# A change to a kernel

A Trainium2 kernel in Tile. Each change is traced through the code before it is run; then its result is given, and at the end why.

## The inputs

From the reference program:

~~~python
D_MODEL = 1024
BATCH = 1
SEQ = 1024
DEPTH = 1
HEAD_DIM = D_MODEL // 16
CONV_HEADS = 6
POOL_GROUPS = 4
SGU_HEADS = 6
CONV_W = CONV_HEADS * HEAD_DIM
POOL_W = POOL_GROUPS * HEAD_DIM
SGU_W = SGU_HEADS * HEAD_DIM
D_MIX = CONV_W + POOL_W + SGU_W
D_IN = 3 * CONV_W + POOL_W + 2 * SGU_W
CONV_K = 3
POOL_WINDOWS = (2, 4, 8, 16)
CHUNK = 128
N_EXPERTS = 32
N_GROUPS = 4
EXPERTS_PER_GROUP = N_EXPERTS // N_GROUPS
TOP_K = 2
D_FF = D_MODEL // 2
ROW_BLOCK = 128
ADA_CHUNKS = 6
DEEPNORM_ALPHA = (2 * DEPTH) ** 0.25
DEEPNORM_BETA = (8 * DEPTH) ** -0.25
LN_EPS = 1e-5
kernel_name = "hybrid_conv_pool_sgu_grouped_moe_deepnorm"
_drawn_inputs = setup_inputs
def setup_inputs(seed: int = 0) -> dict:
    key = jax.random.key(seed)
    ks = jax.random.split(key, 24)
    f32 = jnp.float32
    nrm = lambda k, shape, sc: jax.random.normal(k, shape, f32) * sc
    L, D = DEPTH, D_MODEL
    return {
        "x": nrm(ks[0], (BATCH, SEQ, D), 1.0),
        "c": nrm(ks[1], (BATCH, D), 1.0),
        "w_ada": nrm(ks[2], (L, D, ADA_CHUNKS * D), 0.5 * D ** -0.5),
        "b_ada": nrm(ks[3], (L, ADA_CHUNKS * D), 0.01),
        "w_in": nrm(ks[4], (L, D, D_IN), D ** -0.5),
        "conv_w": nrm(ks[5], (L, CONV_K, CONV_W), CONV_K ** -0.5),
        "conv_b": nrm(ks[6], (L, CONV_W), 0.01),
        "pool_w": nrm(ks[7], (L, POOL_GROUPS, HEAD_DIM, HEAD_DIM), HEAD_DIM ** -0.5),
        "pool_scale": 1.0 + nrm(ks[8], (L, POOL_W), 0.1),
        "sgu_ln_g": 1.0 + nrm(ks[9], (L, SGU_W), 0.01),
        "sgu_ln_b": nrm(ks[10], (L, SGU_W), 0.01),
        "sgu_w": nrm(ks[11], (L, SGU_HEADS, CHUNK, CHUNK), CHUNK ** -0.5),
        "sgu_b": 1.0 + nrm(ks[12], (L, SGU_HEADS, CHUNK), 0.01),
        "w_out": nrm(ks[13], (L, D_MIX, D), DEEPNORM_BETA * D_MIX ** -0.5),
        "ln1_g": 1.0 + nrm(ks[14], (L, D), 0.01),
        "ln1_b": nrm(ks[15], (L, D), 0.01),
        "w_router": nrm(ks[16], (D, N_EXPERTS), D ** -0.5),
        "b_router": nrm(ks[17], (N_EXPERTS,), 0.01),
        "w_gate": nrm(ks[18], (L, N_EXPERTS, D, D_FF), D ** -0.5),
        "w_up": nrm(ks[19], (L, N_EXPERTS, D, D_FF), D ** -0.5),
        "w_down": nrm(ks[20], (L, N_EXPERTS, D_FF, D), DEEPNORM_BETA * D_FF ** -0.5),
        "ln2_g": 1.0 + nrm(ks[21], (L, D), 0.01),
        "ln2_b": nrm(ks[22], (L, D), 0.01),
    }
def setup_inputs(seed=0):
    import zlib
    import numpy as np
    out = dict(_drawn_inputs(seed))
    spreads = {}
    factors = {'b_ada': 3.76,
     'conv_b': 23.793,
     'pool_scale': 6.601,
     'sgu_ln_g': 23.529,
     'sgu_ln_b': 37.513,
     'sgu_b': 25.058,
     'ln1_g': 4.267,
     'ln1_b': 4.443,
     'b_router': 5.821,
     'ln2_g': 170.983,
     'ln2_b': 172.814}
    for name, (base, spread) in spreads.items():
        noise = np.random.default_rng([zlib.crc32(name.encode()), seed]).standard_normal(out[name].shape)
        drawn = base * np.exp(spread * noise) if base else spread * noise
        out[name] = __import__('jax').numpy.asarray(drawn.astype(out[name].dtype))
    for name, factor in factors.items():
        out[name] = (out[name] * factor).astype(out[name].dtype)
    return out
~~~

## The kernel

This version passes the check below. Parts that the changes do not touch are left out, as marked.

~~~python
from contextlib import ExitStack
import concourse.bass as bass
import concourse.tile as tile
from concourse import mybir
from concourse._compat import with_exitstack
F32 = mybir.dt.float32
F32R = mybir.dt.float32r
BF = mybir.dt.bfloat16
I32 = mybir.dt.int32
U32 = mybir.dt.uint32
AF = mybir.ActivationFunctionType
OP = mybir.AluOpType
AX = mybir.AxisListType
PSUM = bass.MemoryType.PSUM
DRAM = bass.MemoryType.DRAM
P = 128
D = 1024
S = 1024
NT = S // P
KD = D // P
HD = 64
CW = 6 * HD
PW = 4 * HD
SW = 6 * HD
WINS = (2, 4, 8, 16)
NE = 32
NG = 4
EPG = NE // NG
FF = 512
KF = FF // P
ALPHA = 2.0 ** 0.25
EPS = 1e-5
NOTOK = 1 << 16
NOID = 2048
NR = 18
AHEAD, FADE = 8, 12
LAST = 2, 2, 3, 0
@with_exitstack
def hybrid_trunk(ctx: ExitStack, tc: tile.TileContext, x, c, w_ada, b_ada, w_in, conv_w, conv_b,
                 pool_w, pool_scale, sgu_ln_g, sgu_ln_b, sgu_w, sgu_b, w_out, ln1_g, ln1_b,
                 w_router, b_router, w_gate, w_up, w_down, ln2_g, ln2_b, out):
    nc = tc.nc
    x = x[0]
    out = out[0]
    w_ada, b_ada, w_in, conv_w, conv_b = w_ada[0], b_ada[0], w_in[0], conv_w[0], conv_b[0]
    pool_w, pool_scale, sgu_w, sgu_b = pool_w[0], pool_scale[0], sgu_w[0], sgu_b[0]
    w_out, w_gate, w_up, w_down = w_out[0], w_gate[0], w_up[0], w_down[0]
    const = ctx.enter_context(tc.tile_pool(name="const", bufs=1))
    rp = ctx.enter_context(tc.tile_pool(name="rp", bufs=NR))
    qp = ctx.enter_context(tc.tile_pool(name="qp", bufs=12))
    sm = ctx.enter_context(tc.tile_pool(name="sm", bufs=2))
    zps = ctx.enter_context(tc.tile_pool(name="zps", bufs=3, space=PSUM))
    tps = ctx.enter_context(tc.tile_pool(name="tps", bufs=2, space=PSUM))
    dram = ctx.enter_context(tc.tile_pool(name="dram", bufs=1, space=DRAM))
    ctx.enter_context(tc.manual_schedule())
    def rt(shape, name, dt=F32):
        return rp.tile(shape, dt, tag="r", name=name)
    def qt(shape, name, dt=F32):
        return qp.tile(shape, dt, tag="q", name=name)
    def small(shape, name, dt=F32, bufs=2):
        return sm.tile(shape, dt, name=name, tag=name, bufs=bufs)
    def zp(name):
        return zps.tile([P, 2, 512], F32, tag="z", name=name)
    def tp(name):
        return tps.tile([P, 512], F32, tag="t", name=name)
    def flat(ps):
        return ps.rearrange("p a b -> p (a b)")
    def bcast(v, n):
        return bass.AP(tensor=v.tensor, offset=v.offset, ap=[[0, P], [1, n]])
    crow = qt([KD, P], "crow")
    nc.scalar.dma_start(crow, c.rearrange("o (k p) -> (o k) p", p=P))
    rows = qt([30, P], "rows")
    def load_rows():
        for r0, v in ((0, b_ada[0:2 * D].rearrange("(b p) -> b p", p=P)), (16, conv_w.rearrange("j (b p) -> (j b) p", p=P)),
                      (25, conv_b.rearrange("(b p) -> b p", p=P)), (28, pool_scale.rearrange("(b p) -> b p", p=P))):
            nc.scalar.dma_start(rows[r0:r0 + v.shape[0]], v)
    load_rows()
    jp = qt([P, P], "jp", I32)
    nc.gpsimd.iota(jp, pattern=[[1, P]], base=0, channel_multiplier=-1)
    ident = const.tile([P, P], F32, name="ident")
    nc.vector.tensor_scalar(ident, jp, 0.0, None, op0=OP.is_equal)
    upper = const.tile([P, P], BF, name="upper")
    nc.vector.tensor_scalar(upper, jp, 0.0, None, op0=OP.is_ge)
    before = const.tile([P, P], BF, name="before")
    nc.vector.tensor_scalar(before, jp, 0.0, None, op0=OP.is_gt)
    ones = const.tile([P, P], F32, name="ones")
    nc.vector.memset(ones, 1.0)
    ones_b = const.tile([P, P], BF, name="ones_b")
    nc.vector.memset(ones_b, 1.0)
    tid = const.tile([P, NT], I32, name="tid")
    nc.gpsimd.iota(tid, pattern=[[P, NT]], base=0, channel_multiplier=1)
    eid = const.tile([P, NE], F32, name="eid")
    nc.gpsimd.iota(eid, pattern=[[1, NE]], base=0, channel_multiplier=0,
                   allow_small_or_imprecise_dtypes=True)
    gkey = const.tile([P, NG], F32, name="gkey")
    nc.gpsimd.iota(gkey, pattern=[[-1, NG]], base=NG, channel_multiplier=0,
                   allow_small_or_imprecise_dtypes=True)
    rcnt = const.tile([P, 2, 16], F32, name="rcnt")
    cnt = qt([P, 16], "cnt")
    nc.gpsimd.iota(cnt, pattern=[[1, 16]], base=1, channel_multiplier=0,
                   allow_small_or_imprecise_dtypes=True)
    for g, win in enumerate(WINS):
        h0 = HD * (g % 2)
        nc.vector.tensor_scalar(rcnt[h0:h0 + HD, g // 2], cnt[h0:h0 + HD], float(win), None, op0=OP.min)
    nc.vector.reciprocal(rcnt, rcnt)
    warm = const.tile([1, 1], F32, name="warm")
    eps = const.tile([P, 1], F32, name="eps")
    nc.vector.memset(eps, EPS)
    ct_ps = tp("ct_ps")
    nc.tensor.transpose(ct_ps[:, :KD], crow, ident[:KD, :KD])
    cact = const.tile([P, KD], F32, name="cact")
    nc.scalar.activation(cact, ct_ps[:, :KD], AF.Silu)
    par = const.tile([P, 30], F32, name="par")
    def turn_rows():
        ps = tp("pt_ps")
        nc.tensor.transpose(ps[:, :30], rows, ident[:30, :30])
        nc.vector.tensor_copy(par, ps[:, :30])
        nc.vector.tensor_scalar(par[:, KD:2 * KD], par[:, KD:2 * KD], 1.0, None, op0=OP.add)
    pw = const.tile([P, 2, P], F32, name="pw")
    nc.gpsimd.memset(pw, 0.0)
    wr = const.tile([P, KD, NE], F32, name="wr")
    br = const.tile([P, NE], F32, name="br")
    sgu = rt([P, 15, P], "sgu")
    wst, bs, lnv = sgu[:, 0:6], sgu[:, 6:9], sgu[:, 9:15].rearrange("p (i a) b -> p i (a b)", i=2)
    def load_params():
        sw_raw = qt([P, 6, P], "sw_raw")
        nc.sync.dma_start(sw_raw, sgu_w.rearrange("h t s -> t h s"))
        for g in range(4):
            h0 = HD * (g % 2)
            nc.sync.dma_start(pw[h0:h0 + HD, g // 2, h0:h0 + HD], pool_w[g])
        for h in range(2):
            nc.sync.dma_start(bs[h * HD:(h + 1) * HD],
# ... lines 133 to 137 left out
        nc.sync.dma_start(br, bcast(b_router, NE))
        return sw_raw
    def turn_ws(sw_raw, g):
        ps = tp("ws_ps")
        for j in range(3):
            nc.tensor.transpose(ps[:, j * P:(j + 1) * P], sw_raw[:, 3 * g + j], ident)
        nc.vector.tensor_mul(wst[:, 3 * g:3 * g + 3], ps[:, :3 * P].rearrange("p (h t) -> p h t", t=P),
                             upper[:, None, :].to_broadcast([P, 3, P]))
    table = dram.tile([S * NE, 2], I32, name="table")
    hrow = dram.tile([S, D], F32, name="hrow")
    acc_d = dram.tile([S, D], F32, name="acc_d")
    def clear_table():
        fill = qt([P, S * NE // P, 2], "fill", I32)
        nc.gpsimd.memset(fill[:, :, 0], NOTOK)
        nc.gpsimd.memset(fill[:, :, 1], 0)
        nc.gpsimd.dma_start(table.rearrange("(p j) w -> p (j w)", p=P), fill.rearrange("p j w -> p (j w)"))
    QC = D // 4
    cond = const.tile([P, 2, KD], F32, name="cond")
    xq, wq, ada_w = [], [], []
    def load_ada(g):
        for i in range(2):
            w = rt([P, 2, 4, QC], "ada_w")
            for h in range(2):
                c0 = h * D + g * QC
                nc.sync.dma_start(w[:, h], w_ada[4 * i * P:(4 * i + 4) * P, c0:c0 + QC].rearrange(
                    "(k p) c -> p k c", p=P))
            ada_w.append(w)
    def load_xq(g, half):
        if half == 0:
            xq.append(rt([P, 2, 4, QC], "x_q"))
        nc.sync.dma_start(xq[g][:, half], x[half * 512:half * 512 + 512, g * QC:(g + 1) * QC].rearrange(
            "(a p) c -> p a c", p=P))
    def load_wq(g):
        w = qt([P, 2, 3 * P], "w_q")
        nc.sync.dma_start(w, w_in[g * QC:(g + 1) * QC, V0:V0 + SW].rearrange("(k p) n -> p k n", p=P))
        wq.append(w)
    def make_cond(g):
        acc = qt([P, 2, QC], "acc0")
        for k in range(KD):
            w = ada_w[2 * g + k // 4][:, :, k % 4]
            if k == 0:
                nc.vector.tensor_scalar(acc, w, cact[:, 0:1], None, op0=OP.mult)
            else:
                nc.vector.scalar_tensor_tensor(acc, w, cact[:, k:k + 1], acc, op0=OP.mult, op1=OP.add)
            yield
        if g == 0:
            turn_rows()
        ps = tp("cs_ps")
        for h in range(2):
            for j in range(2):
                nc.tensor.transpose(ps[:, (2 * h + j) * P:(2 * h + j + 1) * P], acc[:, h, j * P:(j + 1) * P], ident)
        o = cond[:, :, 2 * g:2 * g + 2]
        nc.vector.tensor_reduce(o, ps.rearrange("p (h j q) -> p h j q", h=2, q=P), axis=AX.X, op=OP.add)
        nc.vector.tensor_add(o, o, par[:, 0:2 * KD].rearrange("p (h k) -> p h k", h=2)[:, :, 2 * g:2 * g + 2])
        yield
# ... lines 193 to 196 left out
    order += [("p", b, P0 + b * P) for b in range(2)] + [("u", b, U0 + b * P) for b in range(3)]
    nb = len(order)
    def load_in(i):
        w = qt([P, KD, P], "w_in")
        c0 = order[i][2]
        nc.sync.dma_start(w, w_in[:, c0:c0 + P].rearrange("(k p) n -> p k n", p=P))
        return w
    def split_in(w):
        wh = qt([P, KD, P], "w_hi", F32R)
        nc.scalar.activation(wh, w, AF.Copy)
        wl = qt([P, KD, P], "w_lo", F32R)
        nc.vector.tensor_sub(wl, w, wh.bitcast(F32))
        return wh, wl
    load_ada(0)
    load_xq(0, 0)
    load_wq(0)
    load_xq(0, 1)
    def load_quarter(g):
        load_ada(g)
        load_wq(g)
        load_xq(g, 0)
        load_xq(g, 1)
# ... lines 219 to 222 left out
    for i in range(4):
        hh.append(rt([P, 2, S], f"hh{i}", F32R))
        hl.append(rt([P, 2, S], f"hl{i}", F32R))
    def make_h(half, k):
        ps = tp("xt_ps")
        for j in range(4):
            nc.tensor.transpose(ps[:, j * P:(j + 1) * P], xq[k // 2][:, half, j, k % 2 * P:(k % 2 + 1) * P], ident)
        hf = qt([P, 512], "hf")
        nc.scalar.activation(hf, ps, AF.Identity, scale=cond[:, 1, k:k + 1], bias=cond[:, 0, k:k + 1])
        o = (slice(None), k % 2, slice(half * 512, half * 512 + 512))
        nc.scalar.activation(hh[k // 2][o], hf, AF.Copy)
        nc.gpsimd.tensor_tensor(hl[k // 2][o], hf, hh[k // 2][o].bitcast(F32), op=OP.subtract)
    def z_part(wh, wl, ps, k, h):
        rhh = hh[k // 2][:, k % 2, h * 512:(h + 1) * 512]
        rhl = hl[k // 2][:, k % 2, h * 512:(h + 1) * 512]
        nc.tensor.matmul(ps[:, h], wh, rhh, start=k == 0, stop=False)
        nc.tensor.matmul(ps[:, h], wh, rhl, start=False, stop=False)
        nc.tensor.matmul(ps[:, h], wl, rhh, start=False, stop=k == KD - 1)
    y = []
    def put_y(b, write):
        if not y:
            y.extend(rt([P, KD, 2 * P], f"y{i}") for i in range(4))
        for i in range(4):
            write(y[i][:, b], slice(2 * i * P, (2 * i + 2) * P))
    gc_sb, gb_sb, pool_in, mixed = {}, {}, {}, {}
    def conv(b, ps):
        pr = qt([P, S], "prod")
        nc.vector.tensor_mul(pr, ps, gc_sb[b])
        acc = qt([P, S], "conv")
        nc.scalar.activation(acc, pr, AF.Identity, scale=par[:, 22 + b:23 + b], bias=par[:, 25 + b:26 + b])
        for lag in (1, 2):
            q = 22 + b - 3 * lag
            nc.vector.scalar_tensor_tensor(acc[:, lag:], pr[:, :S - lag], par[:, q:q + 1], acc[:, lag:],
                                           op0=OP.mult, op1=OP.add)
        put_y(b, lambda o, sl: nc.vector.tensor_mul(o, acc[:, sl], gb_sb[b][:, sl]))
    def pool(b, ps):
        p0 = qt([P, S], "pool0")
        nc.scalar.activation(p0, ps, AF.Copy)
        means = qt([P, S], "poolm")
        cur, width = p0, 1
        while width < WINS[2 * b + 1]:
            nxt = qt([P, S], "poolw")
            nc.vector.tensor_add(nxt[:, width:], cur[:, width:], cur[:, :S - width])
            nc.scalar.activation(nxt[:, :width], cur[:, :width], AF.Copy)
            cur, width = nxt, 2 * width
            for g in (2 * b, 2 * b + 1):
                if WINS[g] == width:
                    sl = slice(HD * (g % 2), HD * (g % 2) + HD)
                    nc.vector.scalar_tensor_tensor(means[sl], cur[sl], 1.0 / width, p0[sl],
                                                   op0=OP.mult, op1=OP.subtract)
                    nc.vector.tensor_mul(means[sl, :width], cur[sl, :width], rcnt[sl, b, :width])
                    nc.vector.tensor_sub(means[sl, :width], means[sl, :width], p0[sl, :width])
        pool_in[b] = means
    def pool_mix(b):
        ps = zp("pm_ps")
        for h in range(2):
            nc.tensor.matmul(ps[:, h], pw[:, b], pool_in[b][:, h * 512:(h + 1) * 512], start=True, stop=True)
        put_y(3 + b, lambda o, sl: nc.scalar.activation(o, flat(ps)[:, sl], AF.Copy, scale=par[:, 28 + b:29 + b]))
    vt, vn = {}, []
    v_mv = const.tile([P, NT, 2], F32, name="v_mv")
    def v_turn(t):
        ps = tp("v_ps")[:, :SW]
        for b in range(3):
            nc.tensor.transpose(ps[:, b * P:(b + 1) * P], vt[b][:, t * P:(t + 1) * P], ident)
        if t % 4 == 0:
            vn.append(rt([P, 4, SW], f"vn{t // 4}"))
        st = small([P, 6], "v_st")
        nc.vector.bn_stats(st, ps)
        nc.vector.bn_aggr(v_mv[:, t], st)
        nc.scalar.activation(vn[t // 4][:, t % 4], ps, AF.Copy)
    def v_norm(g):
        r = v_mv[:, 4 * g:4 * g + 4, 1]
        nc.scalar.activation(r, r, AF.Sqrt, bias=eps)
        nc.vector.reciprocal(r, r)
        for j in range(4):
            o, mv = vn[g][:, j], v_mv[:, 4 * g + j]
            nc.vector.tensor_scalar(o, o, mv[:, 0:1], mv[:, 1:2], op0=OP.subtract, op1=OP.mult)
        for i, op in enumerate((OP.mult, OP.add)):
            nc.gpsimd.tensor_tensor(vn[g], vn[g], lnv[:, i:i + 1].to_broadcast([P, 4, SW]), op=op)
    def sgu_mix(j):
        ps = zp("mix_ps")
        for n in range(NT):
            for h in range(2):
                hd = 2 * j + h
                nc.tensor.matmul(ps[h * HD:(h + 1) * HD, n // 4, (n % 4) * P:(n % 4 + 1) * P],
                                 vn[n // 4][:, n % 4, hd * HD:(hd + 1) * HD], wst[:, hd], start=True, stop=True)
        mixed[j] = qt([P, S], "mix")
        nc.vector.tensor_add(mixed[j].rearrange("p (n t) -> p n t", t=P), flat(ps).rearrange("p (n t) -> p n t", t=P),
                             bs[:, j:j + 1, :].to_broadcast([P, NT, P]))
    g2row = const.tile([P, D], F32, name="g2row")
    later = {}
    def ada_rows(acc, i):
        ps = zp("ada_ps")
        for h in range(2):
            nc.tensor.matmul(ps[:, h], ones, acc[:, i * D + h * 512:i * D + (h + 1) * 512], start=True, stop=True)
        return flat(ps)
    def rest_of_ada():
        w = {}
        def load(i):
            if i < 2 * KD:
                j, k = 1 + i // KD, i % KD
                w[i] = rt([P, 2 * D], "ada_w")
                nc.sync.dma_start(w[i], w_ada[k * P:(k + 1) * P, j * 2 * D:(j + 1) * 2 * D])
        def begin(j):
            later[j] = rt([P, 2 * D], "ada_acc")
            nc.gpsimd.memset(later[j], 0.0)
            nc.gpsimd.dma_start(later[j][0:1], b_ada[None, j * 2 * D:(j + 1) * 2 * D])
        begin(1)
        load(0)
        load(1)
        yield
        for i in range(2 * KD):
            if i == KD:
                yield "rows"
                begin(2)
            a = later[1 + i // KD]
            nc.vector.scalar_tensor_tensor(a, w.pop(i), cact[:, i % KD:i % KD + 1], a, op0=OP.mult, op1=OP.add)
            load(i + 2)
            yield
    def rows_first():
        later["g1"] = qt([P, D], "g1row")
        nc.scalar.activation(later["g1"], ada_rows(later[1], 0), AF.Copy)
        later["sh2"] = qt([P, D], "sh2")
        nc.scalar.activation(later["sh2"], ada_rows(later[1], 1), AF.Copy)
    def load_ln1():
        ln1 = later["ln1"] = rt([P, 2, D], "ln1")
        nc.gpsimd.dma_start(ln1[:, 0], bcast(ln1_g[0], D))
        nc.gpsimd.dma_start(ln1[:, 1], bcast(ln1_b[0], D))
    def rows_second():
        ln1 = later["ln1"]
        mod = later["mod"] = rt([P, 2, D], "mod")
        ps = ada_rows(later[2], 0)
        for h in range(2):
            nc.vector.scalar_tensor_tensor(mod[:, h], ps, 1.0, ln1[:, h], op0=OP.add, op1=OP.mult)
        nc.gpsimd.tensor_tensor(mod[:, 1], mod[:, 1], later["sh2"], op=OP.add)
        nc.scalar.activation(g2row, ada_rows(later[2], 1), AF.Copy)
        nc.scalar.activation(ln1, ln1, AF.Copy, scale=ALPHA)
    def finish(i, ps):
        kind, b, _ = order[i]
        if kind in ("gc", "gb", "v"):
            t = qt([P, S], kind)
            nc.scalar.activation(t, flat(ps), AF.Copy)
            {"gc": gc_sb, "gb": gb_sb, "v": vt}[kind][b] = t
        elif kind == "xc":
            conv(b, flat(ps))
        elif kind == "p":
            pool(b, flat(ps))
        else:
            put_y(5 + b, lambda o, sl: nc.vector.tensor_mul(o, flat(ps)[:, sl], mixed[b][:, sl]))
    ysp = {}
    def split_y(t, k0=0, k1=KD):
        if k0 == 0:
            ysp[t] = qt([P, KD, P], "y_hi", F32R), qt([P, KD, P], "y_lo", F32R)
        hi, lo = (v[:, k0:k1] for v in ysp[t])
        v = y[t // 2][:, k0:k1, t % 2 * P:(t % 2 + 1) * P]
        nc.scalar.activation(hi, v, AF.Copy)
        nc.vector.tensor_sub(lo, v, hi.bitcast(F32))
    woh, wol, wo_raw = [], [], []
    def load_wo(i):
        h, k = divmod(i, 4)
        w = qt([P, 2, 512], "wo_raw")
        nc.sync.dma_start(w, w_out[2 * k * P:(2 * k + 2) * P, h * 512:(h + 1) * 512].rearrange("(k p) n -> p k n", p=P))
        nc.gpsimd.tensor_tensor(w, w, later["g1"][:, None, h * 512:(h + 1) * 512].to_broadcast([P, 2, 512]), op=OP.mult)
        wo_raw.append(w)
    def split_wo(i):
        if i % 2 == 0:
            woh.append(rt([P, 4, 512], "woh", F32R))
            wol.append(rt([P, 4, 512], "wol", F32R))
        sl = slice(i % 2 * 2, i % 2 * 2 + 2)
        nc.scalar.activation(woh[-1][:, sl], wo_raw[i], AF.Copy)
        nc.vector.tensor_sub(wol[-1][:, sl], wo_raw[i], woh[-1][:, sl].bitcast(F32))
    zs3 = [zp("z_ps") for _ in range(3)]
    steps = [(h, k) for g in range(4) for h in range(2) for k in (2 * g, 2 * g + 1)]
    wq_split = {}
    def split_wq(g):
        hi, lo = qt([P, 2, 3 * P], "wq_hi", F32R), qt([P, 2, 3 * P], "wq_lo", F32R)
        nc.scalar.activation(hi, wq[g], AF.Copy)
        nc.vector.tensor_sub(lo, wq[g], hi.bitcast(F32))
        wq_split[g] = hi, lo
    def first_blocks(s):
        h, k = steps[s]
        hi, lo = wq_split[k // 2]
        for i in range(3):
            z_part(hi[:, k % 2, i * P:(i + 1) * P], lo[:, k % 2, i * P:(i + 1) * P], zs3[i], k, h)
    ada_steps = rest_of_ada()
    for _ in make_cond(0):
        pass
    load_quarter(3)
    split_wq(0)
    ahead = make_cond(1)
    for s in range(16):
        g, j = divmod(s, 4)
        make_h(*steps[s])
        for _ in range(2):
            next(ahead, None)
        if s:
            first_blocks(s - 1)
        if j == 2:
            for _ in ahead:
                pass
            if g < 3:
                split_wq(g + 1)
            if g < 2:
                ahead = make_cond(g + 2)
    raw[3] = load_in(3)
    raw[4] = load_in(4)
    first_blocks(15)
    sw_raw = load_params()
    next(ada_steps)
    split[3] = split_in(raw.pop(3))
    for i in range(3):
        finish(i, zs3[i])
    split[4] = split_in(raw.pop(4))
    raw[5] = load_in(5)
    clear_table()
    between = {(3, k): [lambda t=k: v_turn(t)] for k in range(KD)}
    between[4, 1] = [lambda: turn_ws(sw_raw, 0)]
    between[4, 4] = [lambda: turn_ws(sw_raw, 1)]
    for b in range(2):
        between[nb - 3 + b, 3] = [lambda b=b: pool_mix(b)]
    between[nb - 2, 5] = [rows_second]
    for k in range(6):
        between.setdefault((nb - 1, k | 1), []).append(lambda k=k: split_wo(k))
    between[nb - 1, 5].append(lambda: split_y(0, 0, KD - 1))
    rows_due = None
    for i in range(3, nb):
        kind, b, _ = order[i]
        if i + 3 < nb:
            raw[i + 3] = load_in(i + 3)
        if i >= nb - 2:
            for k in range(4):
                load_wo(4 * (i - nb + 2) + k)
        if i == nb - 4:
            load_ln1()
        if kind == "u":
            sgu_mix(b)
        ps = zp("z_ps")
        for k in range(KD):
            for h in range(2):
                z_part(split[i][0][:, k], split[i][1][:, k], ps, k, h)
            for f in between.get((i, k), ()):
                f()
        del split[i]
        finish(i, ps)
        if i + 2 < nb:
            split[i + 2] = split_in(raw.pop(i + 2))
        if i in (3, 4):
            v_norm(i - 3)
        if rows_due == i:
            rows_first()
        for _ in range(2):
            if rows_due is None or i > rows_due:
                if next(ada_steps, None) == "rows":
                    rows_due = i + 1
                    break
    split_y(0, KD - 1, KD)
    for k in range(6, KD):
        split_wo(k)
    xres = {}
    def load_x(i):
        xres[i] = rt([P, 2, D], "x_res")
        nc.sync.dma_start(xres[i], x[2 * i * P:(2 * i + 2) * P].rearrange("(a p) d -> p a d", p=P))
    FIXED, DOUBLE = 4, 6
    perm = const.tile([P, NE], I32, name="perm")
    place_of = {}
    def expert(n):
        if n not in place_of:
            place_of[n] = bass.ds(nc.sync.value_load(perm[0:1, n:n + 1], min_val=0, max_val=NE - 1), 1)
        return place_of[n]
    chunks = []
    for n in range(NE + 1):
        if n < NE:
            chunks += [(w_gate, n, 0), (w_up, n, 0), (w_gate, n, 1), (w_up, n, 1)]
        if n:
            chunks += [(w_down, n - 1, 0), (w_down, n - 1, 1)]
    loaded = []
    over = {}
    def any_chunk(w, h, parts):
        t = parts[0]
        a = w.shape[1] // P // 2
        nc.gpsimd.indirect_dma_start(
            out=t, out_offset=None, in_=w.rearrange("e (p h a) n -> (e p h) (a n)", p=P, h=2, a=a),
            in_offset=bass.IndirectOffsetOnAxis(ap=over["w"][:, h:h + 1], axis=0))
        return split_tile(*parts)
    def load_chunk(queue=nc.sync):
        i = len(loaded)
        if i == len(chunks):
            return
        w, n, h = chunks[i]
        at = w[n:n + 1] if n < FIXED else w[expert(n)]
        t = rt([P, 2048], "w_raw")
        ld = queue.dma_start(t, at.rearrange("o (p a) n -> p (o a n)", p=P)[:, h * 2048:(h + 1) * 2048])
        if flow.gone:
            tc.add_manual_dep(ld.ins, flow.last.ins.name, mybir.DependencyInfo(
                mybir.DependencyClass.Sync, mybir.DependencyReason.DATA), reason="a short queue of loads")
        loaded.append(t)
    def split_tile(w, wh=None, wl=None, later=False):
        if wh is None:
            wh = rt([P, 2048], "wh", F32R)
        nc.scalar.activation(wh, w, AF.Copy)
        if wl is None:
            wl = rt([P, 2048], "wl", F32R)
        def rest():
            nc.vector.tensor_sub(wl, w, wh.bitcast(F32))
        if later:
            return (wh, wl), rest
        rest()
        return wh, wl
    hrows, hts, bases = {}, {}, {}
    def project(t, ps, steps):
        hi, lo = ysp[t]
        for k, h in steps:
            wh, wl = (w[2 * h + k // 4][:, k % 4] for w in (woh, wol))
            nc.tensor.matmul(ps[:, h], hi[:, k], wh, start=k == 0, stop=False)
            nc.tensor.matmul(ps[:, h], hi[:, k], wl, start=False, stop=False)
            nc.tensor.matmul(ps[:, h], lo[:, k], wh, start=False, stop=k == KD - 1)
    def residual(t, ps):
        z = qt([P, D], "z1")
        st = small([P, 2, 6], "n1_st")
        for h in range(2):
            o = slice(h * 512, (h + 1) * 512)
            nc.vector.scalar_tensor_tensor(z[:, o], xres[t // 2][:, t % 2, o], ALPHA, ps[:, h], op0=OP.mult, op1=OP.add)
            nc.vector.bn_stats(st[:, h], z[:, o])
        mv = small([P, 2], "n1_mv")
        nc.vector.bn_aggr(mv, st)
        rs = small([P, 2], "n1_rs")
        nc.scalar.activation(rs[:, 0:1], mv[:, 1:2], AF.Sqrt, bias=eps)
        mod = later["mod"]
        h = qt([P, KD, P], "h2")
        nc.vector.scalar_tensor_tensor(h.rearrange("q k p -> q p k"), z.rearrange("q (p k) -> q p k", k=KD), mv[:, 0:1],
                                       mod[:, 0].rearrange("q (p k) -> q p k", k=KD), op0=OP.subtract, op1=OP.mult)
        nc.vector.reciprocal(rs[:, 0:1], rs[:, 0:1])
        for g in range(2):
            o = h[:, 4 * g:4 * g + 4].rearrange("q k p -> q p k")
            nc.vector.scalar_tensor_tensor(o, o, rs[:, 0:1], mod[:, 1].rearrange("q (p k) -> q p k", k=KD)[
                :, :, 4 * g:4 * g + 4], op0=OP.mult, op1=OP.add)
        hrows[t] = h
        nc.gpsimd.dma_start(hrow[t * P:(t + 1) * P], h.rearrange("q k p -> q (k p)"))
        nc.vector.scalar_tensor_tensor(rs[:, 1:2], mv[:, 0:1], -1.0, rs[:, 0:1], op0=OP.mult, op1=OP.mult)
        bases[t] = z, rs
    def load_table(func):
        nc.scalar.activation(warm, eps[0:1], func)
    def norm_base(t):
        z, rs = bases[t]
        nc.scalar.activation(z, z, AF.Identity, scale=rs[:, 0:1], bias=rs[:, 1:2])
    def store_base(t):
        (xn, _), ln1 = bases.pop(t), later["ln1"]
        nc.gpsimd.tensor_tensor(xn, xn, ln1[:, 0], op=OP.mult)
        nc.gpsimd.tensor_tensor(xn, xn, ln1[:, 1], op=OP.add)
        nc.gpsimd.dma_start(acc_d[t * P:(t + 1) * P], xn)
    seen = const.tile([P, NE], BF, name="seen")
    nc.gpsimd.memset(seen, 0.0)
    spacer = const.tile([1, 1], F32, name="spacer")
    picks, places, logits, scatters = {}, {}, {}, []
    ids = const.tile([P, NE], I32, name="ids")
    tabf = const.tile([P, NE], F32, name="tabf")
    nc.gpsimd.memset(tabf, float(NOID))
    slot = const.tile([P, P], BF, name="slot")
    nc.gpsimd.iota(slot, pattern=[[1, P]], base=0, channel_multiplier=0, allow_small_or_imprecise_dtypes=True)
    tpart = const.tile([P, NT, 2], F32, name="tpart")
    nc.gpsimd.iota(tpart[:, :, 0], pattern=[[0, NT]], base=-P, channel_multiplier=1,
                   allow_small_or_imprecise_dtypes=True)
    nc.gpsimd.iota(tpart[:, :, 1], pattern=[[P, NT]], base=P - NOID, channel_multiplier=0,
                   allow_small_or_imprecise_dtypes=True)
    GROUPS = [(0, 1), (2, 3), (4, 5), (6, 7)]
    GROUP_OF = {t: g for g in GROUPS for t in g}
    def route_turn(t):
        h = hrows.pop(t)
        ht = qt([P, KD, P], "h2t")
        for g in range(2):
            ps = tp("h2t_ps")
            for j in range(4):
                nc.tensor.transpose(ps[:, j * P:(j + 1) * P], h[:, 4 * g + j], ident)
            nc.scalar.activation(ht[:, 4 * g:4 * g + 4], ps.rearrange("p (a b) -> p a b", b=P), AF.Copy)
        hts[t] = ht
    def route_logits(t):
        ht = hts.pop(t)
        ps = tp("lg_ps")[:, :NE]
        for k in range(KD):
            nc.tensor.matmul(ps, ht[:, k], wr[:, k], start=k == 0, stop=k == KD - 1)
        g = GROUP_OF[t]
        if t == g[0]:
            logits[g] = small([P, 2, NE], "lg", bufs=1)
        nc.vector.tensor_add(logits[g][:, t - g[0]], ps, br)
    def route_pick(g):
# ... lines 608 to 610 left out
        def wide(v, k):
            return v.to_broadcast([P, n, k])
        nc.vector.tensor_reduce(m[:, 0], lg, axis=AX.X, op=OP.max)
        nc.vector.tensor_tensor(lg, lg, wide(m[:, 0][:, :, None], NE), op=OP.subtract)
# ... lines 615 to 617 left out
        nc.vector.tensor_copy(pay[:, :n, :, 0], tid[:, g[0]:g[0] + n, None].to_broadcast([P, n, 2]))
        nc.vector.tensor_reduce(m[:, 1], pr, axis=AX.X, op=OP.add)
        nc.vector.reciprocal(m[:, 1], m[:, 1])
        nc.vector.tensor_tensor(pr, pr, wide(m[:, 1][:, :, None], NE), op=OP.mult)
# ... lines 622 to 657 left out
    def route_place(g):
        n = len(g)
        oh, ef, mask, pay, who = picks.pop(g)
        ps = tp("pos_ps")[:, :2 * NE].rearrange("p (n e) -> p n e", e=NE)[:, :n]
        for j in range(n):
            earlier = [mask[:, i] for i in range(j)] + ([seen] if g[0] else [])
            nc.tensor.matmul(ps[:, j], before, mask[:, j], start=True, stop=not earlier)
            for i, e in enumerate(earlier):
                nc.tensor.matmul(ps[:, j], ones_b, e, start=False, stop=i == len(earlier) - 1)
        nc.vector.tensor_tensor(oh, oh, ps[:, :, None, :].to_broadcast([P, n, 2, NE]), op=OP.mult)
        pos = small([P, 2, 2], "r_pos")[:, :n]
        nc.vector.tensor_reduce(pos, oh, axis=AX.X, op=OP.add)
        di = small([P, 2, 2], "r_di", I32)[:, :n]
        nc.vector.scalar_tensor_tensor(di, pos, float(NE), ef, op0=OP.mult, op1=OP.add)
        at = small([P, 4, P], "r_at", BF, bufs=1)
        for i in range(2 * n):
# ... lines 674 to 677 left out
    def route_list(g):
        n = len(g)
        at, who = places[g][2:]
        ps = tp("tab_ps")[:, :NE]
        for i in range(4 * n):
            nc.tensor.matmul(ps, at[:, i // 2], who[:, i // 4, i // 2 % 2, i % 2], start=i == 0, stop=i == 4 * n - 1)
        if g[-1] < NT - 1:
            nc.vector.tensor_add(tabf, tabf, ps)
        else:
            nc.vector.tensor_add(ids, tabf, ps)
    def route_store(g):
        n = len(g)
        di, pay = places.pop(g)[:2]
        for j in range(n):
            for q in range(2):
                nc.gpsimd.memset(spacer, 0.0)
                st = nc.gpsimd.indirect_dma_start(
                    out=table, out_offset=bass.IndirectOffsetOnAxis(ap=di[:, j, q:q + 1], axis=0),
                    in_=pay[:, j, q], in_offset=None)
                for o in scatters:
                    tc.declare_no_dep(st.ins, o.ins, reason="slots of other assignments")
                scatters.append(st)
    class Flow:
        split, gone, others, lead, last = 0, 0, 0, 2, None
    flow, ready = Flow(), []
    def slots_used():
        return len(loaded) + flow.split - 2 * flow.gone + flow.others
    def take(later=False):
        w = split_tile(loaded[flow.split], later=later)
        flow.split += 1
        return w
    def fill(reserve, queue=nc.sync):
        while (len(loaded) < len(chunks) and slots_used() + reserve < NR and
               len(loaded) - flow.gone < max(AHEAD, NR - len(loaded) // FADE)):
            load_chunk(queue)
    def part_gone(last):
        flow.last = last
        flow.gone += 1
        ready.pop(0)
        while flow.split < len(chunks) and flow.split - flow.gone < flow.lead and slots_used() + 1 < NR:
            ready.append(take())
        fill(max(1, 5 - (flow.split - flow.gone)))
    load_x(0)
    load_x(1)
    for t in range(NT):
        ps = zp("o_ps")
        ks = [(k, h) for h in range(2) for k in range(KD)]
        project(t, ps, ks[:2])
# ... lines 726 to 753 left out
        if t == NT - 1:
            flow.others = 3
            first = [take(True)]
            fill(3)
            xg = [qt([P, D], f"xg{i}") for i in range(3)]
# ... lines 759 to 778 left out
    load_table(AF.Silu)
    first.append(take(True))
    route_place(GROUPS[-1])
    route_list(GROUPS[-1])
    left = const.tile([P, 2, NE], F32, name="left")
    trips = const.tile([P, NE], F32, name="trips")
    trip_i = const.tile([P, 1], I32, name="trip_i")
    rowbase = const.tile([P, 3], F32, name="rowbase")
    nc.gpsimd.iota(rowbase[:, 0:2], pattern=[[1, 2]], base=0, channel_multiplier=2,
                   allow_small_or_imprecise_dtypes=True)
    nc.gpsimd.iota(rowbase[:, 2:3], pattern=[[0, 1]], base=0, channel_multiplier=NE,
                   allow_small_or_imprecise_dtypes=True)
    ids2 = const.tile([P, NE], I32, name="ids2")
    wts = const.tile([P, NE], F32, name="wts")
    def count_over():
        ps = tp("cnt_ps")[:, :NE]
        nc.tensor.matmul(ps, ones_b, seen, start=True, stop=True)
        nc.vector.tensor_scalar(left[:, 0], ps, float(-P), None, op0=OP.add)
        nc.vector.memset(left[:, 1], 1.0)
    def most_left(first=False):
# ... lines 799 to 812 left out
        nc.vector.scalar_tensor_tensor(scr, left[:, 1], 1.0, oh, op0=OP.mult, op1=OP.mult, accum_out=ef[:, 1:2])
        nc.vector.scalar_tensor_tensor(left[:, 0], oh, float(-P), left[:, 0], op0=OP.mult, op1=OP.add)
        nc.vector.tensor_add(left[:, 1], left[:, 1], oh)
        at = small([P, 1], "o_at")
        nc.vector.scalar_tensor_tensor(at, ef[:, 1:2], float(P * NE), ef[:, 0:1], op0=OP.mult, op1=OP.add)
        ti = small([P, 1], "o_ti", I32)
        nc.vector.tensor_add(ti, at, rowbase[:, 2:3])
# ... lines 820 to 822 left out
        over["t"] = tb
        return ef, oh
    def swap(ef, oh):
        d = small([P, 2], "o_d")
        nc.vector.tensor_scalar(d[:, 0:1], ef[:, 0:1], -1.0, float(DOUBLE), op0=OP.mult, op1=OP.add)
        nc.vector.scalar_tensor_tensor(perm, oh, d[:, 0:1], eid, op0=OP.mult, op1=OP.add)
        nc.vector.tensor_copy(perm[:, DOUBLE:DOUBLE + 1], ef[:, 0:1])
        scr = small([P, NE], "o_scr", bufs=1)
        idf = small([P, NE], "o_idf", bufs=1)
        nc.vector.tensor_copy(idf, ids)
        nc.vector.scalar_tensor_tensor(scr, idf, 1.0, oh, op0=OP.mult, op1=OP.mult, accum_out=d[:, 0:1])
        nc.vector.tensor_sub(d[:, 1:2], idf[:, DOUBLE:DOUBLE + 1], d[:, 0:1])
        nc.vector.scalar_tensor_tensor(ids2, oh, d[:, 1:2], idf, op0=OP.mult, op1=OP.add)
        nc.vector.tensor_copy(ids2[:, DOUBLE:DOUBLE + 1], d[:, 0:1])
    def swap_weights(oh):
        d = small([P, 1], "o_dw")
        scr = small([P, NE], "o_scr", bufs=1)
        raw = tab.bitcast(F32)[:, :, 1]
        nc.vector.scalar_tensor_tensor(scr, raw, 1.0, oh, op0=OP.mult, op1=OP.mult, accum_out=d)
        nc.vector.tensor_scalar(wts, oh, -1.0, 1.0, op0=OP.mult, op1=OP.add)
        nc.vector.tensor_mul(wts, wts, raw)
        nc.vector.scalar_tensor_tensor(wts, oh, raw[:, DOUBLE:DOUBLE + 1], wts, op0=OP.mult, op1=OP.add)
        nc.vector.tensor_copy(wts[:, DOUBLE:DOUBLE + 1], d)
    def count_trips():
        nc.vector.tensor_scalar(trips, left[:, 0], 0.0, None, op0=OP.is_gt)
        for m in range(1, S // P - 1):
            nc.vector.scalar_tensor_tensor(trips, left[:, 0], float(m * P), trips, op0=OP.is_gt, op1=OP.add)
        tot = small([P, 1], "o_tot")
        nc.vector.tensor_reduce(tot, trips, axis=AX.X, op=OP.add)
        nc.vector.tensor_copy(trip_i, tot)
    def weight_rows(ef):
        at = small([P, 1], "o_at")
        nc.vector.tensor_scalar(at, ef[:, 0:1], float(2 * P), None, op0=OP.mult)
        wi = small([P, 2], "o_wi", I32)
        nc.vector.tensor_scalar(wi, rowbase[:, 0:2], at, None, op0=OP.add)
        over["w"] = wi
    bound = S - 1
    seq = [(n, i) for n in range(NE) for i in range(2 if n == DOUBLE else 1)]
    def slots(b):
        n, i = b
        return over["t"][:, 0:1] if i else (ids if n < FIXED else ids2)[:, n:n + 1]
    def weights(b):
        n, i = b
        return over["t"].bitcast(F32)[:, 1:2] if i else wts[:, n:n + 1]
    def gather(idx, dst):
        nc.gpsimd.indirect_dma_start(
            out=dst, out_offset=None, in_=hrow, in_offset=bass.IndirectOffsetOnAxis(ap=idx, axis=0),
            bounds_check=bound, oob_is_err=False)
    xs, hs = {}, {}
    def turn_part(e, src, g):
        if g == 0:
            xs[e] = qt([P, KD, P], "x_hi", F32R), qt([P, KD, P], "x_lo", F32R)
        hi, lo = xs[e]
        ps = tp("xg_ps")
        for j in range(4):
            nc.tensor.transpose(ps[:, j * P:(j + 1) * P], src[:, (4 * g + j) * P:(4 * g + j + 1) * P], ident)
        o = hi[:, 4 * g:4 * g + 4].rearrange("p a b -> p (a b)")
        nc.scalar.activation(o, ps, AF.Copy)
        nc.vector.tensor_sub(lo[:, 4 * g:4 * g + 4].rearrange("p a b -> p (a b)"), ps, o.bitcast(F32))
    def gate_up_part(e, ps, k, m, part):
        hi, lo = xs[e]
        wh, wl = part
        for k in range(k, k + 4):
            o = slice((k % 4) * 512, (k % 4 + 1) * 512)
            nc.tensor.matmul(ps[:, m], hi[:, k], wh[:, o], start=k == 0, stop=False)
            nc.tensor.matmul(ps[:, m], hi[:, k], wl[:, o], start=False, stop=False)
            last = nc.tensor.matmul(ps[:, m], lo[:, k], wh[:, o], start=False, stop=k == KD - 1)
        return last
    GU_ORDER = ((0, 0), (0, 1), (4, 0), (4, 1))
    def swiglu(e, ps):
        gh = qt([P, 2, FF], "m_gh")
        g, h = gh[:, 0], gh[:, 1].rearrange("q (k p) -> q k p", k=KF)
        nc.scalar.activation(g, ps[:, 0], AF.Silu)
        nc.vector.tensor_mul(h.rearrange("q k p -> q p k"), g.rearrange("q (p k) -> q p k", k=KF),
                             ps[:, 1].rearrange("q (p k) -> q p k", k=KF))
        hs[e] = h
    def turn_h(e):
        h = hs.pop(e)
        ps = tp("mh_ps")
        for j in range(KF):
            nc.tensor.transpose(ps[:, j * P:(j + 1) * P], h[:, j], ident)
        hl_ = qt([P, 2, KF, P], "m_hl", F32R)
        hi, lo = hl_[:, 0], hl_[:, 1]
        nc.scalar.activation(hi.rearrange("p a b -> p (a b)"), ps, AF.Copy)
        nc.vector.tensor_sub(lo.rearrange("p a b -> p (a b)"), ps, hi.rearrange("p a b -> p (a b)").bitcast(F32))
        return hi, lo
    def down_part(hl_, ps, i, part):
        hi, lo = hl_
        wh, wl = part
        for k in (2 * i, 2 * i + 1):
            for h in range(2):
                o = slice((k % 2) * D + h * 512, (k % 2) * D + h * 512 + 512)
                nc.tensor.matmul(ps[:, h], hi[:, k], wh[:, o], start=k == 0, stop=False)
                nc.tensor.matmul(ps[:, h], hi[:, k], wl[:, o], start=False, stop=False)
                last = nc.tensor.matmul(ps[:, h], lo[:, k], wh[:, o], start=False, stop=k == KF - 1)
        return last
    def give(ps, wgt, idx):
        o = qt([P, D], "m_o")
        nc.vector.scalar_tensor_tensor(o, flat(ps), wgt, g2row, op0=OP.mult, op1=OP.mult)
        nc.gpsimd.indirect_dma_start(
            out=acc_d, out_offset=bass.IndirectOffsetOnAxis(ap=idx, axis=0), in_=o, in_offset=None,
            bounds_check=bound, oob_is_err=False, compute_op=OP.add)
    sent = [0]
    ln2 = []
    def load_ln2():
        ln2.append(rt([P, 2, D], "ln2"))
        nc.sync.dma_start(ln2[0][:, 0], bcast(ln2_g[0], D))
        nc.sync.dma_start(ln2[0][:, 1], bcast(ln2_b[0], D))
    def gather_to(q):
        while sent[0] < min(q, len(seq)):
            gather(slots(seq[sent[0]]), xg[sent[0] % 3])
            sent[0] += 1
    def turn_blocks(n, g):
        for b in seq:
            if b[0] == n:
                turn_part(b, xg[seq.index(b) % 3], g)
# ... lines 939 to 946 left out
    tab = const.tile([P, NE, 2], I32, name="tab")
    nc.gpsimd.dma_start(tab, table[0:P * NE].rearrange("(p e) w -> p e w", p=P))
    count_over()
    chosen = most_left(True)
    swap(*chosen)
    done = []
    for n in range(NE):
# ... lines 954 to 956 left out
        ps = [zp("gu_ps") for _ in now]
        def gate_up(i):
            for b, p in zip(now, ps):
                last = gate_up_part(b, p, *GU_ORDER[i], ready[0])
            if i == 3:
                for b, p in zip(now, ps):
                    swiglu(b, p)
            part_gone(last)
        def down(blocks, turned, between=None):
            po = [zp("d_ps") for _ in blocks]
            for i in range(2):
                for p, v in zip(po, turned):
                    last = down_part(v, p, i, ready[0])
                if i == 0 and between:
                    between()
                part_gone(last)
            for b, p in zip(blocks, po):
                give(p, weights(b), slots(b))
# ... lines 975 to 1006 left out
        ps = zp("gu_ps")
# ... lines 1008 to 1021 left out
    mv2 = const.tile([P, NT, 2], F32, name="mv2")
    def first_stats(t):
        z, mv = zt[t // 2][:, t % 2], mv2[:, t]
        st = small([P, 2, 6], "n2_st")
        for h in range(2):
            nc.vector.bn_stats(st[:, h], z[:, h * 512:(h + 1) * 512])
        nc.vector.bn_aggr(mv, st)
        nc.vector.tensor_scalar(mv[:, 0:1], mv[:, 0:1], -1.0, None, op0=OP.mult)
        nc.scalar.activation(mv[:, 1:2], mv[:, 1:2], AF.Sqrt, bias=eps)
    def mean(t):
        scr = qt([P, D], "scr")
        nc.scalar.activation(scr, zt[t // 2][:, t % 2], AF.Copy, scale=-1.0 / D, accum_out=mv2[:, t, 0:1])
    def deviation(t):
        mv = mv2[:, t]
        scr = qt([P, D], "scr")
        nc.scalar.activation(scr, zt[t // 2][:, t % 2], AF.Square, bias=mv[:, 0:1], accum_out=mv[:, 1:2])
        nc.scalar.activation(mv[:, 1:2], mv[:, 1:2], AF.Sqrt, bias=eps, scale=1.0 / D)
    def affine(t):
        z, mv = zt[t // 2][:, t % 2], mv2[:, t]
        nc.vector.reciprocal(mv[:, 1:2], mv[:, 1:2])
        nc.vector.scalar_tensor_tensor(z, z, mv[:, 0:1], ln2[:, 0], op0=OP.add, op1=OP.mult)
        w = D // 2 if t == NT - 1 else D
        for o in range(0, D, w):
            sl = slice(o, o + w)
            nc.vector.scalar_tensor_tensor(z[:, sl], z[:, sl], mv[:, 1:2], ln2[:, 1, sl], op0=OP.mult, op1=OP.add)
            nc.sync.dma_start(out[t * P:(t + 1) * P, sl], z[:, sl])
# ... lines 1048 to 1055 left out
_INS = ["x", "c", "w_ada", "b_ada", "w_in", "conv_w", "conv_b", "pool_w", "pool_scale", "sgu_ln_g", "sgu_ln_b",
        "sgu_w", "sgu_b", "w_out", "ln1_g", "ln1_b", "w_router", "b_router", "w_gate", "w_up", "w_down",
        "ln2_g", "ln2_b"]
def kernel(**inputs):
# ... lines 1060 to 1064 left out
    for name in _INS:
        a = _np.ascontiguousarray(inputs[name])
        arrays[f"in_{name}_dram"] = a
        args[name] = nc.dram_tensor(f"in_{name}_dram", a.shape, mybir.dt.from_np(a.dtype), kind="ExternalInput").ap()
    out = nc.dram_tensor("out_0_dram", (1, S, D), F32, kind="ExternalOutput").ap()
# ... lines 1070 to 1074 left out
~~~

## The check

Each version is built for the chip and then run in the instruction-level simulator with its race detector on. The run must end, and the outputs must be finite and agree with the reference within bounds. A version can fail by a data race, a semaphore race, a deadlock, NaN or inf, wrong values, a read of memory that it has not written, or a refusal by the build. The simulator fills memory that was never written with NaN and refuses most reads of bytes that still belong to an earlier tile. Tile gives a tile its slot at its first write; tiles of one tag take their slots in the order in which the code first writes them, while other ready work may be reordered; a deadlock over slots is found when the kernel is built.

## Change 1, to the kernel above

~~~diff
--- before.py
+++ after.py
@@ -83,8 +83,8 @@
     nc.vector.tensor_scalar(upper, jp, 0.0, None, op0=OP.is_ge)
     before = const.tile([P, P], BF, name="before")
     nc.vector.tensor_scalar(before, jp, 0.0, None, op0=OP.is_gt)
-    ones = const.tile([P, P], F32, name="ones")
-    nc.vector.memset(ones, 1.0)
+    ones = const.tile([P, P], F32R, name="ones")
+    nc.vector.tensor_scalar(ones, jp, 0.0, 1.0, op0=OP.mult, op1=OP.add)
     ones_b = const.tile([P, P], BF, name="ones_b")
     nc.vector.memset(ones_b, 1.0)
     tid = const.tile([P, NT], I32, name="tid")
@@ -311,11 +311,22 @@
                              bs[:, j:j + 1, :].to_broadcast([P, NT, P]))
     g2row = const.tile([P, D], F32, name="g2row")
     later = {}
-    def ada_rows(acc, i):
-        ps = zp("ada_ps")
-        for h in range(2):
-            nc.tensor.matmul(ps[:, h], ones, acc[:, i * D + h * 512:i * D + (h + 1) * 512], start=True, stop=True)
-        return flat(ps)
+    def ada_rows(j, i, use):
+        parts, ps = [], []
+        def split_half(h):
+            parts.append(qt([P, 2, 512], "ada_hl", F32R))
+            hi, lo = (parts[h][:, q] for q in range(2))
+            a = later[j][:, i * D + h * 512:i * D + (h + 1) * 512]
+            nc.scalar.activation(hi, a, AF.Copy)
+            nc.vector.tensor_sub(lo, a, hi.bitcast(F32))
+        def sums(h):
+            if h == 0:
+                ps.append(zp("ada_ps"))
+            for q in range(2):
+                nc.tensor.matmul(ps[0][:, h], ones, parts[h][:, q], start=q == 0, stop=q == 1)
+            if h == 1:
+                use(flat(ps[0]))
+        return [lambda h=h, f=f: f(h) for h in range(2) for f in (split_half, sums)]
     def rest_of_ada():
         w = {}
         def load(i):
@@ -339,24 +350,24 @@
             nc.vector.scalar_tensor_tensor(a, w.pop(i), cact[:, i % KD:i % KD + 1], a, op0=OP.mult, op1=OP.add)
             load(i + 2)
             yield
-    def rows_first():
-        later["g1"] = qt([P, D], "g1row")
-        nc.scalar.activation(later["g1"], ada_rows(later[1], 0), AF.Copy)
-        later["sh2"] = qt([P, D], "sh2")
-        nc.scalar.activation(later["sh2"], ada_rows(later[1], 1), AF.Copy)
+    def row(name):
+        def use(ps):
+            later[name] = qt([P, D], name)
+            nc.scalar.activation(later[name], ps, AF.Copy)
+        return use
     def load_ln1():
         ln1 = later["ln1"] = rt([P, 2, D], "ln1")
         nc.gpsimd.dma_start(ln1[:, 0], bcast(ln1_g[0], D))
         nc.gpsimd.dma_start(ln1[:, 1], bcast(ln1_b[0], D))
-    def rows_second():
+    def modulation(ps):
         ln1 = later["ln1"]
         mod = later["mod"] = rt([P, 2, D], "mod")
-        ps = ada_rows(later[2], 0)
         for h in range(2):
             nc.vector.scalar_tensor_tensor(mod[:, h], ps, 1.0, ln1[:, h], op0=OP.add, op1=OP.mult)
         nc.gpsimd.tensor_tensor(mod[:, 1], mod[:, 1], later["sh2"], op=OP.add)
-        nc.scalar.activation(g2row, ada_rows(later[2], 1), AF.Copy)
         nc.scalar.activation(ln1, ln1, AF.Copy, scale=ALPHA)
+    def gate2(ps):
+        nc.scalar.activation(g2row, ps, AF.Copy)
     def finish(i, ps):
         kind, b, _ = order[i]
         if kind in ("gc", "gb", "v"):
@@ -440,7 +451,8 @@
     between[4, 4] = [lambda: turn_ws(sw_raw, 1)]
     for b in range(2):
         between[nb - 3 + b, 3] = [lambda b=b: pool_mix(b)]
-    between[nb - 2, 5] = [rows_second]
+    for k, f in enumerate(ada_rows(2, 0, modulation) + ada_rows(2, 1, gate2)):
+        between.setdefault((nb - 3, k), []).append(f)
     for k in range(6):
         between.setdefault((nb - 1, k | 1), []).append(lambda k=k: split_wo(k))
     between[nb - 1, 5].append(lambda: split_y(0, 0, KD - 1))
@@ -469,10 +481,12 @@
         if i in (3, 4):
             v_norm(i - 3)
         if rows_due == i:
-            rows_first()
+            for k, f in enumerate(ada_rows(1, 0, row("g1")) + ada_rows(1, 1, row("sh2"))):
+                between.setdefault((i + 1, k), []).append(f)
         for _ in range(2):
             if rows_due is None or i > rows_due:
-                if next(ada_steps, None) == "rows":
+                s = next(ada_steps, "end")
+                if s == "rows":
                     rows_due = i + 1
                     break
     split_y(0, KD - 1, KD)
~~~

### Trace

1. Hunks in order.
   - `ones`: dtype F32 to F32R in `const`, same 512 bytes per partition. The memset is replaced by a VectorE `tensor_scalar` on `jp`.
   - `ada_rows`: now returns four closures. It adds q-tag tiles `ada_hl` ([P, 2, 512], 4096 bytes) and uses one z-tag PSUM tile `ada_ps`.
   - `rows_first` becomes `row(name)`. `rows_second` becomes `modulation` and `gate2`.
   - `between[nb - 2, 5]` is dropped. Eight closures go to `(nb - 3, 0..7)`.
   - The `rows_due` branch puts eight closures at `(i + 1, 0..7)`.
   - The default of `next` becomes "end".

2. `ones`. `tensor_scalar(ones, jp, 0.0, 1.0, op0=OP.mult, op1=OP.add)` reads `jp`, int32 from -127 to 127. The product is +0 or -0, and adding 1 gives exactly 1. VectorE computes in fp32 and converts integer inputs. `jp` is written by the iota above, and `ident`, `upper` and `before` read it just before, so the new read comes within its life. Both scalars are immediates. The matmul takes `ones` and `parts[h][:, q]`, both F32R, and each is written as F32R by its producer (`tensor_scalar`, `activation`, `tensor_sub`). `z_part` has the same operand pairing. The printed lines show no other reader of `ones`; left-out lines might hold one and are not guessed at.

3. Block count. `D_IN` = 3*384 + 256 + 2*384 = 2176 = 17*128, so one 128-column block each gives nb = 17 (lines 193 to 196 are left out, but the width and the last five entries agree). Blocks 0 to 2 are "v" through `zs3`, 12 and 13 are "p", and 14 to 16 are "u". Thus nb - 3 = 14.

4. When does `later[1]` finish, and when is it read? One `next` precedes the loop and runs `begin(1)`. At i = 3, 4, 5, 6, two steps each run accumulation steps 0 to 7. At i = 7 the first `next` yields "rows", so rows_due = 8. At i = 8 `rows_due == i` schedules closures at (9, 0..7), and `i > rows_due` is false, so no step runs. At i = 9 the closures run inside the k loop and read the complete `later[1]`. Only after `finish(9)` does `next` run `begin(2)`. All eight closures have run by then, since k reaches 7. No entry of `between` existed at 9, and the dictionary is not altered under the iteration at key (i, k).

5. When does `later[2]` finish? Steps 8, 9 run at i = 9; 10, 11 at 10; 12, 13 at 11; 14, 15 at 12. At i = 13 `next` ends and returns "end", which is not "rows". The closures at 14 look up `later[j]` only inside `split_half`, so building the list before the loop touches no missing key. The bias DMA, the memset and the accumulation precede the read in code.

6. Closure order. The comprehension yields split 0, sums 0, split 1, sums 1, with `h=h, f=f` bound. `parts` gains index 0 at k = 0 and index 1 at k = 2; `sums` reads them at k = 1 and 3. The `use` callback runs at k = 3, and at k = 7 for the second list. So `g1` is set at (9, 3) and `sh2` at (9, 7). `modulation` at (14, 3) reads `sh2`; `load_wo` first reads `g1` at i = 15; `ln1` is loaded at i = nb - 4 = 13. Every name exists before its read, and the g2row write lands at (14, 7).

7. Could the z tag (3 slots) run out at i = 14? `sgu_mix(0)` writes `mix_ps`, and its VectorE add frees it in code before z_ps. Live then: z_ps; `ada_ps` from k = 1; and at k = 3 `pool_mix(0)`, put in the list first, takes `pm_ps`. That is three. `put_y` reads `pm_ps` at once, and `sums(1)` then writes the second bank of the already placed `ada_ps`. The second `ada_ps` at k = 5 comes after both releases. At i = 9 only z_ps and one `ada_ps` are live. No first write waits on an instruction later in the code.

8. PSUM accumulation. Each `sums(h)` is one adjacent pair, start at q = 0 and stop at q = 1, into `ps[0][:, h]`, 512 fp32 = one 2 KiB bank. The open z groups sit in other tiles' banks. The Trainium skill's PSUM page says `first_mm` clears bits only in the bank holding the output, so the z sums at k = 1..7 keep their bits.

9. The q tag (12 slots), i = 14, by hand. Split 14 and 15 take 4 and raw 16 takes 1 (raw 17 does not exist). `g1` and `sh2` make 7, `pool_in[0]` and `[1]` 9, `mixed[0]` 10, one `ada_hl` 11. The second `ada_hl` at k = 2 follows the matmuls that last read the first; even if both overlap, it is 12. At k = 3 `pool_in[0]` and `sh2` end. At i = 9: split 9 and 10 take 4, raw 11 and 12 take 2, then `g1`, `sh2`, `ada_hl`: 9. The exact order of blocks 3 to 11 is left out, but conv needs gc and gb of its own b. At i = 15, `sh2` no longer stands beside four `wo_raw` tiles, which lowers that count.

10. The r tag (18 slots) is tight. At i = 9: hh and hl 8, y 4, vn 2, sgu 1, `later[1]` 1, `ada_w` 8 and 9: 18. Does `begin(2)` need a nineteenth? It follows the last read of `later[1]` at (9, 6) in code, so that slot is released by work already issued. At i = 14: 15 + `later[2]` + `ln1` + `mod` = 18, with the last `ada_w` consumed at i = 12. It fits exactly, and `later[2]` ends at (14, 6). `woh` and `wol` start at (16, 1), after hh[0] and hl[0] are spent, as before.

11. Cross-engine order. PE at (9, 1) waits on the ScalarE copy and VectorE subtraction of (9, 0). Those stand behind conv work of finish(8), which needs z_ps of block 8, already issued. At 14 the VectorE queue holds pool(1) of finish(13) and the mix add, both fed by earlier matmuls. The waits point backward in code, and Tile derives them from tile accesses.

12. Values. `hi` is the F32R rounding and `lo` the F32R remainder, so ones times (hi + lo) loses only the remainder's rounding. `modulation` keeps the order: both `mod` halves read `ln1` before the ALPHA scaling. Its VectorE ops have one PSUM input, and GpSimd reads only SBUF (`mod`, `sh2`).

13. Names reused in the outer function: `s`, `k`, `f` are plain loop variables. `first_blocks(s)` takes its own argument, and the `split_wo` and `pool_mix` lambdas bind defaults, so nothing stale is read.

14. Weighing. No fault was found. The riskiest new access is the `mod` write at (14, 3), the eighteenth r tile; it closes because `w.pop(i)` has consumed the last `ada_w` at i = 12. The remaining doubt is the builder's acceptance of the F32R `ones` from an int32 source. The forecast is that the version will pass.

Verdict before the run: it passes the check (chance of passing: 88 in 100).

### Result

The version passed the check.

## Why change 1 passed

A near version deadlocked:

~~~text
DeadlockException: Deadlock detected!
Tile ada_hl_1575 (needed by I-1576, InstActivation from kernel.py::320) is waiting for a slot of tag 'q' of pool 'qp' (bufs=12); all of that tag's slots are held by g1_1115, mix_1566, poolm_1431, sh2_1152, w_hi_1450, w_hi_1533, w_lo_1452, w_lo_1535, wo_raw_1537, wo_raw_1540, wo_raw_1543, wo_raw_1546.
If the tiles on a line above must be live at the same time, raise bufs= for their tag or give some of them another tag.
  line 1085, in kernel: with tile.TileContext(nc) as tc:
~~~

From that version to this one:

~~~diff
--- before.py
+++ after.py
@@ -453,5 +453,5 @@
         between[nb - 3 + b, 3] = [lambda b=b: pool_mix(b)]
     for k, f in enumerate(ada_rows(2, 0, modulation) + ada_rows(2, 1, gate2)):
-        between.setdefault((nb - 2, k), []).append(f)
+        between.setdefault((nb - 3, k), []).append(f)
     for k in range(6):
         between.setdefault((nb - 1, k | 1), []).append(lambda k=k: split_wo(k))
@@ -490,5 +490,4 @@
                     rows_due = i + 1
                     break
-                if s == "end": print("END", i, nb)
     split_y(0, KD - 1, KD)
     for k in range(6, KD):
~~~

The place that decides is the twelve slots of tag `q`. `ada_rows` adds `ada_hl` tiles, and the line that keeps them within the limit is `between.setdefault((nb - 3, k), []).append(f)`, which puts the work in block 14.

There the count is four split weights, one raw weight, `g1`, `sh2`, two `pool_in` tiles and one `mixed`: 10. Two `ada_hl` tiles make 12. `modulation` at k = 3 then ends `sh2`.

With `nb - 2`, block 15 starts with four `load_wo` calls. The message's holders fit this: four `wo_raw`, two `w_hi`, two `w_lo`, `g1`, `sh2`, `poolm` and `mix` make 12, and `ada_hl_1575` is the thirteenth. No holder can leave first. `split_wo` releases `wo_raw` only in block 16; `sh2` waits for `modulation`, which needs the `ada_hl` sums; `g1` is read again by the `load_wo` calls of block 16, whose tiles come after `ada_hl` in the tag; the other releases follow PE work coded at or after those sums (the message names holders, so this chain is read from the code).

The deciding rule is that live tiles of one tag may not exceed `bufs`. It comes from the code and the message. Tile found it while building, so no program reached a chip.

The trace in hindsight. Step 9 decided it: its block-14 count of 12 recounts correctly, and it noticed that "`sh2` no longer stands beside four `wo_raw` tiles". That crowding already filled the twelve slots in block 15 before the change; with an `ada_hl` tile added to it, the near version stopped.



Step 14 put the risk at the eighteenth r tile. That count of 18 is right, but the near version's run shows the `q` tag running out.

Steps 3, 9 and 11 rest partly on left-out lines, 9 and 11 on the order of blocks 3 to 11; step 9's 9 at i = 9 assumes no `gc` or `gb` tile is live there. The pass settles, for build and simulator, the doubt over F32R `ones` from an int32 source; the chip was not run.

To carry over. When moved work adds tiles to a shared tag, list every tile of that tag live at the new place, including those loaded at that iteration's start, and check that none of the releases needed waits on the new work itself.
